# A change to a kernel

A Trainium2 kernel in raw Bass for eight cores. Each change is traced through the code before it is run; then its result is given, and at the end why.

## The inputs

From the reference program:

~~~python
D_MODEL = 1024
BATCH = 8
SEQ = 4096
DEPTH = 1
D_MIX = D_MODEL
D_A = D_MIX // 2
D_B = D_MIX - D_A
N_HEADS_A = 4
HEAD_DIM_A = D_A // N_HEADS_A
CHUNK = 128
POOL_WINDOWS = (2, 4, 8, 16)
N_POOL_GROUPS = len(POOL_WINDOWS)
POOL_GROUP_DIM = D_B // N_POOL_GROUPS
D_FF = 4 * D_MODEL
N_MOD = 6
EPS = 1e-6
def setup_inputs(seed: int = 0) -> dict:
    key = jax.random.key(seed)
    ks = jax.random.split(key, 20)
    f32 = jnp.float32
    nrm = lambda k, shape, scale: jax.random.normal(k, shape, f32) * scale
    return {
        "x": nrm(ks[0], (BATCH, SEQ, D_MODEL), 1.0),
        "c": nrm(ks[1], (BATCH, D_MODEL), 1.0),
        "w_ada": nrm(ks[2], (D_MODEL, N_MOD * D_MODEL), 0.5 * D_MODEL ** -0.5),
        "b_ada": nrm(ks[3], (N_MOD * D_MODEL,), 0.01),
        "norm1_pre": 1.0 + nrm(ks[4], (D_MODEL,), 0.02),
        "norm1_post": 1.0 + nrm(ks[5], (D_MODEL,), 0.02),
        "w_in": nrm(ks[6], (D_MODEL, 2 * D_A + D_B), D_MODEL ** -0.5),
        "w_spatial": nrm(ks[7], (N_HEADS_A, CHUNK, CHUNK), 0.5 * CHUNK ** -0.5),
        "b_spatial": 1.0 + nrm(ks[8], (N_HEADS_A, CHUNK), 0.02),
        "ln_v_gain": 1.0 + nrm(ks[9], (D_A,), 0.02),
        "ln_v_bias": nrm(ks[10], (D_A,), 0.02),
        "w_pool": nrm(ks[11], (N_POOL_GROUPS, POOL_GROUP_DIM, POOL_GROUP_DIM), POOL_GROUP_DIM ** -0.5),
        "b_pool": nrm(ks[12], (N_POOL_GROUPS, POOL_GROUP_DIM), 0.02),
        "pool_scale": 1.0 + nrm(ks[13], (D_B,), 0.02),
        "w_out": nrm(ks[14], (D_MIX, D_MODEL), D_MIX ** -0.5),
        "norm2_pre": 1.0 + nrm(ks[15], (D_MODEL,), 0.02),
        "norm2_post": 1.0 + nrm(ks[16], (D_MODEL,), 0.02),
        "w_fc1": nrm(ks[17], (DEPTH, D_MODEL, D_FF), D_MODEL ** -0.5)[0],
        "w_fc2": nrm(ks[18], (D_FF, D_MODEL), D_FF ** -0.5),
    }
~~~

## The kernel

This version passes the check below. Parts that the changes do not touch are left out, as marked.

~~~python
import contextlib
import numpy as np
import concourse.bass as bass
import concourse.mybir as mybir
from concourse.bass_utils import run_bass_kernel_spmd
F32 = mybir.dt.float32
BF16 = mybir.dt.bfloat16
I32 = mybir.dt.int32
AF = mybir.ActivationFunctionType
ALU = mybir.AluOpType
D = 1024
SEQ = 4096
T = 256
NJ = 32
EPS = 1e-6
C_C, C_N1, C_N2, C_LG, C_LB, C_BP, C_PS, C_RC = 0, 8, 16, 24, 28, 32, 36, 40
NCV = 40 + 64
G1, SH1, G2, SH2 = 32, 0, 40, 16
CH_COL = {0: 0, 1: 8, 3: 16, 4: 24}
MB = (6, 7)
FB = (4, 5)
class Count:
    def __init__(self, sem):
        self.sem = sem
        self.n = 0
    def up(self, ins):
        self.n += 1
        ins.then_inc(self.sem, 1)
    def wait(self, e):
        e.wait_ge(self.sem, self.n)
SEMS = (
    "l_cv", "l_g1", "l_g2", "l_bt", "l_ws", "l_mk", "l_id", "l_wp", "l_win0", "l_win1", "l_wout",
    "l_fc1_0", "l_fc1_1", "l_fc1_2", "l_fc1_3",
    "l_wa0", "l_wa1", "l_wa2", "l_ba0", "l_ba1", "l_x0", "l_x1", "l_x2", "st_x0", "st_x1", "st_x2",
    "f2p0", "f2p1", "f2p2", "f2w0", "f2w1", "f2w2", "f2r0", "f2r1", "f2r2",
    "p_mod", "p_brd", "p_bt", "p_tr", "p_z", "p_u", "p_v", "p_sp", "p_pool", "p_o", "p_fc1", "p_fc2",
    "a_th", "a_prod", "a_wsp", "a_sq1", "a_sq2", "a_h1", "a_h2", "a_t1", "a_t2", "a_z", "a_u", "a_vg", "a_vq",
    "a_sqm", "a_relu", "a_sqf",
    "d_sc", "d_acc", "d_row", "d_gp", "d_mc", "d_wm", "d_bt", "d_step", "d_r1", "d_r2", "d_h1", "d_h2", "d_t1",
    "d_t2", "d_zc", "d_diff", "d_rm", "d_ssms", "d_ssfs", "d_rf", "d_ad", "d_rv", "d_vn", "d_evs", "d_evp", "d_gm", "d_res", "d_gf", "d_resf",
    "g_init", "g_ya", "g_hid",
)
def build(NT=16):
    S_ = NT * T
    nc = bass.Bass("TRN2", target_bir_lowering=False)
    def dt_in(name, shape):
        return nc.dram_tensor(name, shape, F32, kind="ExternalInput").ap()
# ... lines 48 to 50 left out
    n2pb_d = dt_in("n2pb", [128, D])
    bspb_d = dt_in("bspb", [128, 512])
    mask_d = dt_in("mask", [128, 512])
    wspT_d = dt_in("wspT", [128, 512])
    ident_d = dt_in("ident", [128, 128])
    wpool_d = dt_in("wpool", [128, 512])
    bada_d = dt_in("bada", [1, 6144])
    wada_d = dt_in("wada", [128, 8 * 6144])
    win_d = dt_in("w_in", [128, 8 * 1536])
    wout_d = dt_in("w_out", [128, 8 * 1024])
    fc1_d = dt_in("w_fc1", [128, 8 * 4096])
    fc2_d = dt_in("w_fc2", [4096, D])
    out_d = nc.dram_tensor("out", [S_, D], F32, kind="ExternalOutput").ap()
    fc2s_d = nc.dram_tensor("fc2s", [4096, D], BF16, kind="Internal").ap()
    with contextlib.ExitStack() as st:
        def sb(name, shape, dt):
            return st.enter_context(nc.sbuf_tensor(name, shape, dt))
        w_in_sb = sb("w_in_sb", [128, 8, 1536], BF16)
# ... lines 69 to 72 left out
        wpool_sb = sb("wpool_sb", [128, 4, 128], BF16)
# ... lines 74 to 78 left out
        cv = sb("cv", [128, NCV], F32)
# ... lines 80 to 83 left out
        hP = sb("hP", [128, 2, 8, T], BF16)
        junk = sb("junk", [128, 4, 512], BF16)
        ubf = sb("ubf", [128, 4, T], BF16)
        vg = sb("vg", [128, 2, 512], F32)
        vn = sb("vn", [128, 2, 512], BF16)
        Z = sb("Z", [128, 4, 272], F32)
        pt = sb("pt", [128, 2, 272], F32)
        diff = sb("diff", [128, 4, T], BF16)
        tmpS = sb("tmpS", [128, 4, 128], F32)
        yT = sb("yT", [128, 8, T], BF16)
        tmp = sb("tmp", [128, 2, 512], F32)
        rl = sb("rl", [128, 2, 512], F32)
        hid = sb("hid", [128, 3, 512], BF16)
        ps = st.enter_context(nc.psum_tensor("ps", [128, 8, 512], F32))
        S = {n: st.enter_context(nc.semaphore(n)) for n in SEMS}
        def bank_bf(b):
            return ps[:, b, :].bitcast(BF16)
        def stg4(ti):
            return tmp[:, ti, :] if ti < 2 else vg[:, ti - 2, :]
        def xs(slot, s):
            return xb[:, slot, s * 1024:(s + 1) * 1024]
        top = [0]
        def smcol(n):
            a = top[0]
            top[0] += n
            assert top[0] <= 96
            return a
        c_th, c_hf, c_sc = smcol(8), smcol(8), smcol(8)
        c_ss1, c_ss2 = smcol(2), smcol(2)
        c_vs, c_vq, c_mean, c_msq, c_var = smcol(2), smcol(2), smcol(2), smcol(2), smcol(2)
        c_ssm, c_ssms, c_ssf, c_ssfs = smcol(2), smcol(1), smcol(4), smcol(2)
        k_1, k_v, k_m, k_2, k_f = smcol(8), smcol(8), smcol(4), smcol(8), smcol(8)
        r1, rv, r2, rf = (sm[:, k + 2:k + 4] for k in (k_1, k_v, k_2, k_f))
        rm = sm[:, k_m + 1:k_m + 2]
        scv = sm[:, c_sc:c_sc + 8]
        wada_v = wada_d.rearrange("p (b k c) -> p b k c", b=24, k=8)
        win_v = win_d.rearrange("p (k n) -> p k n", k=8)
        fc1_v = fc1_d.rearrange("p (k n) -> p k n", k=8)
        def wa_stage(b):
            return xb[:, b % 3, :].rearrange("p (k c) -> p k c", c=256)
        def rows2(dram, i):
            return dram[i * T:(i + 1) * T, :].rearrange("(s p) d -> p s d", p=128)
        def slab_rows(dram, q):
            return dram[q * 256:(q + 1) * 256, :].rearrange("(j p) n -> p j n", p=128)
        def slab_loads(sl, G):
            first = len([g for g in range(16) if g % 3 == sl and g <= G])
            later = len([g for g in range(16, G + 1) if g % 3 == sl])
            return first, later
# ... lines 132 to 145 left out
        def sp_x_load(e, i):
            if i >= 3:
                e.wait_ge(S["st_x%d" % (i % 3)], 16 * (i // 3))
            else:
                e.wait_ge(S["d_acc"], 22 + i)
            e.dma_start(out=xb[:, i % 3, :].rearrange("p (s d) -> p s d", s=2),
                        in_=rows2(x_d, i)).then_inc(S["l_x%d" % (i % 3)], 16)
        def sync_program(e):
            e.dma_start(out=cv[:], in_=cvec_d[:, :]).then_inc(S["l_cv"], 16)
            e.dma_start(out=gp1[:], in_=n1pb_d[:, :]).then_inc(S["l_g1"], 16)
            e.dma_start(out=gp2[:], in_=n2pb_d[:, :]).then_inc(S["l_g2"], 16)
            e.dma_start(out=Bt[:].rearrange("p h t -> p (h t)"), in_=bspb_d[:, :]).then_inc(S["l_bt"], 16)
            e.dma_start(out=vg[:, 0, :], in_=wspT_d[:, :]).then_inc(S["l_ws"], 16)
            e.dma_start(out=vg[:, 1, :], in_=mask_d[:, :]).then_inc(S["l_mk"], 16)
            for b in range(24):
                if b >= 3:
                    e.wait_ge(S["d_acc"], b - 2)
                e.dma_start(out=wa_stage(b), in_=wada_v[:, b, :, :]).then_inc(S["l_wa%d" % (b % 3)], 16)
                if b >= 2:
                    e.wait_ge(S["p_mod"], b - 1)
                e.dma_start(out=rl[0:1, b % 2, 0:256],
                            in_=bada_d[0:1, b * 256:(b + 1) * 256]).then_inc(S["l_ba%d" % (b % 2)], 16)
# ... lines 168 to 186 left out
        def pool_slab(e, G):
            if G >= 16:
                return
            sl = G % 3
            if G >= 3:
                e.wait_ge(S["p_fc2"], G - 2)
                e.wait_ge(S["f2w%d" % sl], 16 * (G // 3))
            e.dma_start(out=fc2buf[:, sl, :, :], in_=slab_rows(fc2_d, G)).then_inc(S["f2p%d" % sl], 16)
        def pool_mix(e, i, m):
            if m == 8:
                for s in range(2):
                    e.wait_ge(S["d_evs"], 2 * i + s + 1)
                    if s == 0:
                        e.wait_ge(S["a_u"], 2 * i + 2)
                        if i > 0:
                            e.wait_ge(S["p_o"], 4 * i)
                    e.tensor_tensor(out=yT[:, 0:4, s * 128:(s + 1) * 128], in0=tmpS[:],
                                    in1=ubf[:, :, s * 128:(s + 1) * 128], op=ALU.mult).then_inc(S["g_ya"], 1)
        def gpsimd_program(e):
            e.memset(ones[:], 1.0).then_inc(S["g_init"], 1)
            e.memset(Z[:, :, 0:16], 0.0).then_inc(S["g_init"], 1)
            e.dma_start(out=ident[:], in_=ident_d[:, :]).then_inc(S["l_id"], 16)
            e.dma_start(out=wpool_sb[:].rearrange("p g d -> p (g d)"), in_=wpool_d[:, :]).then_inc(S["l_wp"], 16)
            for hh in range(2):
                e.dma_start(out=w_in_sb[:, hh * 4:(hh + 1) * 4, :],
                            in_=win_v[:, hh * 4:(hh + 1) * 4, :]).then_inc(S["l_win%d" % hh], 16)
            e.wait_ge(S["p_mod"], 9)
            e.dma_start(out=w_out_sb[:], in_=wout_d.rearrange("p (k n) -> p k n", k=8)).then_inc(S["l_wout"], 16)
            for q in range(4):
                e.wait_ge(S["p_mod"], 13 + 4 * q if q < 3 else 24)
                e.dma_start(out=fc1_sb[:, 2 * q:2 * q + 2, :],
                            in_=fc1_v[:, 2 * q:2 * q + 2, :]).then_inc(S["l_fc1_%d" % q], 16)
# ... lines 219 to 237 left out
        def pe_transposes(e, n, act_h, dve_h, act_t, dve_t, i):
            for s in range(2):
                e.wait_ge(S[act_h] if s == 0 else S[dve_h], i + 1)
                if n == 1 and i > 0:
                    e.wait_ge(S["a_t2"] if s == 0 else S["d_t2"], i)
                if n == 2:
                    e.wait_ge(S["d_gm"], 4 * i + 4)
                for k in range(8):
                    ins = e.transpose(out=bank_bf(MB[s])[:, k * 128:(k + 1) * 128],
                                      in_=hbf[:, s, k * 128:(k + 1) * 128], identity=ident[:])
                ins.then_inc(S["p_tr"], 1)
        def pe_mix(e, i, m):
# ... lines 250 to 263 left out
            elif m == 6:
                for cp in range(2):
                    e.wait_ge(S["a_z"], 2 * i + cp + 1)
                    for cc in range(2):
                        c = cp * 2 + cc
                        for k in range(8):
                            ins = e.matmul(ps[:, MB[cp], cc * T:(cc + 1) * T], lhsT=w_in_sb[:, k, c * 128:(c + 1) * 128],
                                           rhs=hT[:, k, :], start=(k == 0), stop=(k == 7))
                    ins.then_inc(S["p_u"], 1)
                for s in range(2):
                    e.wait_ge(S["a_u"], 2 * i + s + 1)
                    for k in range(8):
                        ins = e.matmul(ps[:, MB[s], :], lhsT=hT[:, k, s * 128:(s + 1) * 128],
                                       rhs=w_in_sb[:, k, 512:1024], start=(k == 0), stop=(k == 7))
                    ins.then_inc(S["p_v"], 1)
            elif m == 8:
                for s in range(2):
                    e.wait_ge(S["d_vn"], 2 * i + s + 1)
                    e.wait_ge(S["a_vg"], 2 * i + s + 1)
                    for h in range(4):
                        ins = e.matmul(ps[:, MB[s], h * 128:(h + 1) * 128], lhsT=vn[:, s, h * 128:(h + 1) * 128],
                                       rhs=wsp_sb[:, h, :], start=True, stop=True)
                    ins.then_inc(S["p_sp"], 1)
            elif m == 9:
                e.wait_ge(S["d_diff"], i + 1)
                for gp_ in range(2):
                    e.wait_ge(S["d_evs"], 2 * i + gp_ + 1)
                    for gg in range(2):
                        g = gp_ * 2 + gg
                        ins = e.matmul(ps[:, MB[gp_], gg * T:(gg + 1) * T], lhsT=wpool_sb[:, g, :], rhs=diff[:, g, :],
                                       start=True, stop=True)
                    ins.then_inc(S["p_pool"], 1)
            elif m in (10, 11):
                s = m - 10
                if s == 0:
                    e.wait_ge(S["g_ya"], 2 * i + 2)
                    e.wait_ge(S["d_evp"], 2 * i + 2)
                for hf in range(2):
                    if s == 1:
                        e.wait_ge(S["d_gm"], 4 * i + hf + 1)
                    for k in range(8):
                        ins = e.matmul(ps[:, MB[hf], :], lhsT=yT[:, k, s * 128:(s + 1) * 128],
                                       rhs=w_out_sb[:, k, hf * 512:(hf + 1) * 512], start=(k == 0), stop=(k == 7))
                    ins.then_inc(S["p_o"], 1)
            elif m == 15:
                pe_transposes(e, 2, "a_h2", "d_h2", "a_t2", "d_t2", i)
# ... lines 310 to 327 left out
        def tensor_program(e):
            e.wait_ge(S["g_init"], 1)
            for b in range(24):
# ... lines 331 to 337 left out
                e.matmul(ps[0:1, pr, 0:256], lhsT=ones[0:1, 0:1], rhs=rl[0:1, b % 2, 0:256],
                         start=False, stop=True).then_inc(S["p_mod"], 1)
                e.wait_ge(S["d_row"], b + 1)
                chunk = b // 4
# ... lines 342 to 347 left out
                else:
                    col0 = CH_COL[chunk] + (b % 4) * 2
                    for q in range(2):
                        ins = e.matmul(ps[:, 0, col0 + q:col0 + q + 1], lhsT=tmp[0:1, b % 2, q * 128:(q + 1) * 128],
                                       rhs=ones[0:1, 0:1], start=True, stop=True)
                ins.then_inc(S["p_brd"], 1)
            e.wait_ge(S["d_wm"], 1)
            e.matmul(ps[:, 1, :], lhsT=ones[:, :], rhs=vg[:, 0, :], start=True, stop=True).then_inc(S["p_bt"], 1)
            e.wait_ge(S["l_id"], 16)
            e.wait_ge(S["l_wp"], 16)
            e.wait_ge(S["l_win0"], 16)
            e.wait_ge(S["l_win1"], 16)
            e.wait_ge(S["l_wout"], 16)
            e.wait_ge(S["a_wsp"], 1)
            e.wait_ge(S["d_mc"], 3)
            e.wait_ge(S["d_bt"], 1)
# ... lines 364 to 389 left out
        def act_norm_h(e, i, r_ready, r_ap, done):
            e.wait_ge(S[r_ready], i + 1)
            if done == "a_h2" or i > 0:
                e.wait_ge(S["p_tr"], 4 * i + (2 if done == "a_h2" else 0))
            e.activation(out=hbf[:, 0, :], in_=xs(i % 3, 0), func=AF.Identity, scale=r_ap[:, 0:1]).then_inc(S[done], 1)
        def act_norm_t(e, i, n, gcol, shcol, done):
            e.wait_ge(S["p_tr"], 4 * i + 2 * n - 1)
            for k in range(8):
                ins = e.activation(out=hP[:, i % 2, k, 0:128], in_=bank_bf(MB[0])[:, k * 128:(k + 1) * 128],
                                   func=AF.Identity, scale=mc[:, gcol + k:gcol + k + 1], bias=mc[:, shcol + k:shcol + k + 1])
            ins.then_inc(S[done], 1)
        def act_mix(e, i, m):
# ... lines 402 to 410 left out
                act_norm_h(e, i, "d_r1", r1, "a_h1")
            elif m == 4:
                act_norm_t(e, i, 1, G1, SH1, "a_t1")
            elif m == 5:
                if i > 0:
                    e.wait_ge(S["d_zc"], i)
                    e.wait_ge(S["d_diff"], i)
                for gp_ in range(2):
                    e.wait_ge(S["p_z"], 2 * i + gp_ + 1)
                    e.activation(out=Z[:, 2 * gp_:2 * gp_ + 2, 16:272],
                                 in_=ps[:, MB[gp_], :].rearrange("p (g t) -> p g t", g=2),
                                 func=AF.Identity).then_inc(S["a_z"], 1)
            elif m == 6:
                for cp in range(2):
                    e.wait_ge(S["p_u"], 2 * i + cp + 1)
                    if i > 0:
                        e.wait_ge(S["g_ya"], 2 * i)
                    e.activation(out=ubf[:, 2 * cp:2 * cp + 2, :].rearrange("p c t -> p (c t)"), in_=ps[:, MB[cp], :],
                                 func=AF.Gelu_apprx_tanh).then_inc(S["a_u"], 1)
                for s in range(2):
                    e.wait_ge(S["p_v"], 2 * i + s + 1)
                    if i == 0:
                        e.wait_ge(S["a_wsp"], 1)
                        e.wait_ge(S["p_bt"], 1)
                    elif s == 0:
                        e.wait_ge(S["d_res"], 4 * i)
                        if i > 1:
                            e.wait_ge(S["d_resf"], 4 * (i - 1))
                    e.activation(out=vg[:, s, :], in_=ps[:, MB[s], :], func=AF.Gelu_apprx_tanh,
                                 accum_out=sm[:, c_vs + s:c_vs + s + 1]).then_inc(S["a_vg"], 1)
                    e.wait_ge(S["a_vg"], 2 * i + s + 1)
                    e.activation(out=junk[:, 2 + s, :], in_=vg[:, s, :], func=AF.Square,
                                 accum_out=sm[:, c_vq + s:c_vq + s + 1]).then_inc(S["a_vq"], 1)
            elif m in (10, 11):
                s = m - 10
                for hf in range(2):
                    n = 4 * i + 2 * s + hf
                    e.wait_ge(S["p_o"], n + 1)
                    if s == 1 and hf == 0:
                        e.wait_ge(S["d_ssms"], 2 * i + 1)
                    e.activation(out=junk[:, 2 + hf, :], in_=ps[:, MB[hf], :], func=AF.Square,
                                 accum_out=sm[:, c_ssm + hf:c_ssm + hf + 1]).then_inc(S["a_sqm"], 1)
            elif m == 13:
                for s in range(2):
                    e.wait_ge(S["d_res"], 4 * i + 2 * s + 2)
                    if s == 1:
                        e.wait_ge(S["a_sq2"], 2 * i + 1)
                    e.activation(out=junk[:, 0:2, :].rearrange("p a c -> p (a c)"), in_=xs(slot, s), func=AF.Square,
                                 accum_out=sm[:, c_ss2 + s:c_ss2 + s + 1]).then_inc(S["a_sq2"], 1)
            elif m == 14:
                act_norm_h(e, i, "d_r2", r2, "a_h2")
            elif m == 15:
                act_norm_t(e, i, 2, G2, SH2, "a_t2")
        def scalar_program(e):
            e.wait_ge(S["l_cv"], 16)
            e.activation(out=sm[:, c_th:c_th + 8], in_=cv[:, C_C:C_C + 8], func=AF.Tanh, scale=0.5).then_inc(S["a_th"], 1)
            e.wait_ge(S["d_sc"], 2)
            for b in range(24):
# ... lines 469 to 497 left out
        def dve_rstd(e, step, src, c0, n, inv_d, ready):
            vv, r = sm[:, c0:c0 + n], sm[:, c0 + n:c0 + 2 * n]
            t, u = sm[:, c0 + 2 * n:c0 + 3 * n], sm[:, c0 + 3 * n:c0 + 4 * n]
            step.up(e.tensor_scalar(out=vv, in0=src, scalar1=inv_d, scalar2=EPS, op0=ALU.mult, op1=ALU.add))
            step.wait(e)
            step.up(e.tensor_scalar(out=r.bitcast(I32), in0=vv.bitcast(I32), scalar1=-0.5, scalar2=1597463007.0,
                                    op0=ALU.mult, op1=ALU.add))
            for it in range(2):
                step.wait(e)
                step.up(e.tensor_tensor(out=t, in0=r, in1=r, op=ALU.mult))
                step.wait(e)
                step.up(e.scalar_tensor_tensor(out=u, in0=t, scalar=-0.5, in1=vv, op0=ALU.mult, op1=ALU.mult))
                step.wait(e)
                ins = e.scalar_tensor_tensor(out=r, in0=u, scalar=1.5, in1=r, op0=ALU.add, op1=ALU.mult)
                if it == 0:
                    step.up(ins)
                else:
                    ins.then_inc(S[ready], 1)
        def dve_norm_h(e, i, r_ready, r_ap, done):
            e.wait_ge(S[r_ready], i + 1)
            if done == "d_h2" or i > 0:
                e.wait_ge(S["p_tr"], 4 * i + (2 if done == "d_h2" else 0))
            e.tensor_scalar(out=hbf[:, 1, :], in0=xs(i % 3, 1), scalar1=r_ap[:, 1:2], scalar2=None,
                            op0=ALU.mult).then_inc(S[done], 1)
        def dve_norm_t(e, i, n, gcol, shcol, done):
            e.wait_ge(S["p_tr"], 4 * i + 2 * n)
            for k in range(8):
                ins = e.tensor_scalar(out=hP[:, i % 2, k, 128:256], in0=bank_bf(MB[1])[:, k * 128:(k + 1) * 128],
                                      scalar1=mc[:, gcol + k:gcol + k + 1], scalar2=mc[:, shcol + k:shcol + k + 1],
                                      op0=ALU.mult, op1=ALU.add)
            ins.then_inc(S[done], 1)
        def dve_pooling(e, step, i, g):
            m = g + 1
            w = 1 << m
            src = Z[:, g, :]
            if g < 2:
                e.wait_ge(S["a_z"], 2 * i + 1)
            else:
                e.wait_ge(S["a_z"], 2 * i + 2)
            for k in range(m):
                lo = (1 << (k + 1)) - 1
                sh = 1 << k
                dst = pt[:, k % 2, :]
                step.wait(e)
                step.up(e.tensor_tensor(out=dst[:, lo:272], in0=src[:, lo:272], in1=src[:, lo - sh:272 - sh], op=ALU.add))
                src = dst
            step.wait(e)
            if g == 0 and i > 0:
                e.wait_ge(S["p_pool"], 2 * i)
            ins = e.scalar_tensor_tensor(out=diff[:, g, :], in0=src[:, 16:272], scalar=1.0 / w, in1=Z[:, g, 16:272],
                                         op0=ALU.mult, op1=ALU.subtract)
            if i == 0:
                step.up(ins)
                oth = pt[:, m % 2, 0:16]
                step.wait(e)
                step.up(e.tensor_tensor(out=oth, in0=src[:, 16:32], in1=cv[:, C_RC + 16 * g:C_RC + 16 * g + 16],
                                        op=ALU.mult))
                step.wait(e)
                ins = e.tensor_tensor(out=diff[:, g, 0:16], in0=oth, in1=Z[:, g, 16:32], op=ALU.subtract)
            if g == 3:
                ins.then_inc(S["d_diff"], 1)
            else:
                step.up(ins)
        def dve_mix(e, step, i, m):
            slot = i % 3
            if m == 1:
                e.wait_ge(S["a_sq1"], 2 * i + 2)
                dve_rstd(e, step, sm[:, c_ss1:c_ss1 + 2], k_1, 2, 1.0 / D, "d_r1")
            elif m == 3:
                dve_norm_h(e, i, "d_r1", r1, "d_h1")
            elif m == 4:
                dve_norm_t(e, i, 1, G1, SH1, "d_t1")
            elif m == 5:
                if i > 0:
                    e.wait_ge(S["d_diff"], i)
                    e.tensor_copy(out=Z[:, :, 0:16], in_=Z[:, :, 256:272]).then_inc(S["d_zc"], 1)
                    e.wait_ge(S["d_zc"], i)
            elif m == 6:
                dve_pooling(e, step, i, 0)
                dve_pooling(e, step, i, 1)
                mean, msq, var = sm[:, c_mean:c_mean + 2], sm[:, c_msq:c_msq + 2], sm[:, c_var:c_var + 2]
                e.wait_ge(S["a_vg"], 2 * i + 2)
                step.up(e.tensor_scalar(out=mean, in0=sm[:, c_vs:c_vs + 2], scalar1=1.0 / 512, scalar2=None, op0=ALU.mult))
                step.wait(e)
                step.up(e.tensor_tensor(out=msq, in0=mean, in1=mean, op=ALU.mult))
                step.wait(e)
                e.wait_ge(S["a_vq"], 2 * i + 2)
                step.up(e.scalar_tensor_tensor(out=var, in0=sm[:, c_vq:c_vq + 2], scalar=1.0 / 512, in1=msq,
                                               op0=ALU.mult, op1=ALU.subtract))
                step.wait(e)
                dve_rstd(e, step, var, k_v, 2, 1.0, "d_rv")
                e.wait_ge(S["d_rv"], i + 1)
                for s in range(2):
                    if i > 0:
                        e.wait_ge(S["p_sp"], 2 * i)
                    e.tensor_scalar(out=vn[:, s, :], in0=vg[:, s, :], scalar1=sm[:, c_mean + s:c_mean + s + 1],
                                    scalar2=rv[:, s:s + 1], op0=ALU.subtract, op1=ALU.mult).then_inc(S["d_vn"], 1)
            elif m == 7:
                dve_pooling(e, step, i, 2)
                dve_pooling(e, step, i, 3)
            elif m == 8:
                for s in range(2):
                    e.wait_ge(S["p_sp"], 2 * i + s + 1)
                    if 2 * i + s > 0:
                        e.wait_ge(S["g_ya"], 2 * i + s)
                    for h in range(4):
                        ins = e.scalar_tensor_tensor(out=tmpS[:, h, :], in0=ps[:, MB[s], h * 128:(h + 1) * 128],
                                                     scalar=cv[:, C_LG + h:C_LG + h + 1], in1=Bt[:, h, :],
                                                     op0=ALU.mult, op1=ALU.add)
                    ins.then_inc(S["d_evs"], 1)
            elif m == 9:
                for gp_ in range(2):
                    e.wait_ge(S["p_pool"], 2 * i + gp_ + 1)
                    if i > 0:
                        e.wait_ge(S["p_o"], 4 * i)
                    for gg in range(2):
                        g = gp_ * 2 + gg
                        ins = e.tensor_scalar(out=yT[:, 4 + g, :], in0=ps[:, MB[gp_], gg * T:(gg + 1) * T],
                                              scalar1=cv[:, C_BP + g:C_BP + g + 1], scalar2=cv[:, C_PS + g:C_PS + g + 1],
                                              op0=ALU.add, op1=ALU.mult)
                    ins.then_inc(S["d_evp"], 1)
            elif m in (10, 11):
                s = m - 10
                for hf in range(2):
                    ti = 2 * s + hf
                    e.wait_ge(S["a_sqm"], 4 * i + ti + 1)
                    if ti == 0 and i > 0:
                        e.wait_ge(S["d_res"], 4 * i)
                        if i > 1:
                            e.wait_ge(S["d_resf"], 4 * (i - 1))
                    if ti == 2:
                        e.wait_ge(S["d_vn"], 2 * i + 2)
                    e.tensor_tensor(out=stg4(ti), in0=ps[:, MB[hf], :], in1=gp1[:, hf * 512:(hf + 1) * 512],
                                    op=ALU.mult).then_inc(S["d_gm"], 1)
                if s == 1:
                    e.wait_ge(S["d_res"], 4 * i + 2)
                e.tensor_tensor(out=sm[:, c_ssms:c_ssms + 1], in0=sm[:, c_ssm:c_ssm + 1],
                                in1=sm[:, c_ssm + 1:c_ssm + 2], op=ALU.add).then_inc(S["d_ssms"], 1)
                e.wait_ge(S["d_ssms"], 2 * i + s + 1)
                dve_rstd(e, step, sm[:, c_ssms:c_ssms + 1], k_m, 1, 1.0 / D, "d_rm")
                e.wait_ge(S["d_rm"], 2 * i + s + 1)
                for hf in range(2):
                    ti = 2 * s + hf
                    xh = xs(slot, s)[:, hf * 512:(hf + 1) * 512]
                    e.wait_ge(S["d_gm"], 4 * i + ti + 1)
                    e.scalar_tensor_tensor(out=xh, in0=stg4(ti), scalar=rm[:, 0:1], in1=xh,
                                           op0=ALU.mult, op1=ALU.add).then_inc(S["d_res"], 1)
            elif m == 13:
                e.wait_ge(S["a_sq2"], 2 * i + 2)
                dve_rstd(e, step, sm[:, c_ss2:c_ss2 + 2], k_2, 2, 1.0 / D, "d_r2")
            elif m == 14:
                dve_norm_h(e, i, "d_r2", r2, "d_h2")
            elif m == 15:
                dve_norm_t(e, i, 2, G2, SH2, "d_t2")
        def vector_program(e):
            step = Count(S["d_step"])
            e.wait_ge(S["a_th"], 1)
            e.tensor_scalar(out=sm[:, c_hf:c_hf + 8], in0=sm[:, c_th:c_th + 8], scalar1=1.0, scalar2=0.5,
                            op0=ALU.add, op1=ALU.mult).then_inc(S["d_sc"], 1)
            e.wait_ge(S["d_sc"], 1)
            e.wait_ge(S["l_cv"], 16)
            e.tensor_tensor(out=scv, in0=sm[:, c_hf:c_hf + 8], in1=cv[:, C_C:C_C + 8], op=ALU.mult).then_inc(S["d_sc"], 1)
            gates = 0
            for b in range(24):
# ... lines 662 to 678 left out
                if chunk in (2, 5):
                    gp = gp1 if chunk == 2 else gp2
                    cols = slice((b % 4) * 256, (b % 4) * 256 + 256)
                    e.wait_ge(S["p_brd"], b + 1)
                    e.wait_ge(S["l_g1"] if chunk == 2 else S["l_g2"], 16)
                    e.tensor_tensor(out=gp[:, cols], in0=ps[:, 6 + b % 2, 0:256], in1=gp[:, cols],
                                    op=ALU.mult).then_inc(S["d_gp"], 1)
            e.wait_ge(S["p_brd"], 24)
            e.tensor_copy(out=mc[:, 0:32], in_=ps[:, 0, 0:32]).then_inc(S["d_mc"], 1)
            e.wait_ge(S["d_mc"], 1)
            e.scalar_tensor_tensor(out=mc[:, 32:40], in0=mc[:, 8:16], scalar=1.0, in1=cv[:, C_N1:C_N1 + 8],
                                   op0=ALU.add, op1=ALU.mult).then_inc(S["d_mc"], 1)
            e.scalar_tensor_tensor(out=mc[:, 40:48], in0=mc[:, 24:32], scalar=1.0, in1=cv[:, C_N2:C_N2 + 8],
                                   op0=ALU.add, op1=ALU.mult).then_inc(S["d_mc"], 1)
            e.wait_ge(S["l_ws"], 16)
            e.wait_ge(S["l_mk"], 16)
            e.tensor_tensor(out=vg[:, 0, :], in0=vg[:, 0, :], in1=vg[:, 1, :], op=ALU.mult).then_inc(S["d_wm"], 1)
            e.wait_ge(S["p_bt"], 1)
            e.wait_ge(S["l_bt"], 16)
            for h in range(4):
                ins = e.scalar_tensor_tensor(out=Bt[:, h, :], in0=ps[:, 1, h * 128:(h + 1) * 128],
                                             scalar=cv[:, C_LB + h:C_LB + h + 1], in1=Bt[:, h, :],
                                             op0=ALU.mult, op1=ALU.add)
            ins.then_inc(S["d_bt"], 1)
            e.wait_ge(S["d_bt"], 1)
            e.wait_ge(S["d_mc"], 3)
            e.wait_ge(S["d_gp"], 8)
            for m in range(1, 16):
                dve_mix(e, step, 0, m)
            for i in range(NT):
                for jp in range(16):
                    if i + 1 < NT:
                        dve_mix(e, step, i + 1, jp)
                for b_ in range(4):
                    e.wait_ge(S["a_sqf"], 4 * i + b_ + 1)
                    if b_ == 0:
                        e.wait_ge(S["d_res"], 4 * min(i + 2, NT))
                    hf = b_ % 2
                    e.tensor_tensor(out=stg4(b_), in0=ps[:, b_, :], in1=gp2[:, hf * 512:(hf + 1) * 512],
                                    op=ALU.mult).then_inc(S["d_gf"], 1)
                ssf = sm[:, c_ssf:c_ssf + 4].rearrange("p (s h) -> p s h", h=2)
                e.tensor_tensor(out=sm[:, c_ssfs:c_ssfs + 2], in0=ssf[:, :, 0], in1=ssf[:, :, 1],
# ... lines 721 to 732 left out
            def _(e):
                tensor_program(e)
            @block.scalar
            def _(e):
                scalar_program(e)
            @block.vector
            def _(e):
                vector_program(e)
            @block.gpsimd
            def _(e):
                gpsimd_program(e)
            @block.sync
            def _(e):
                sync_program(e)
    return nc
def _host_inputs(inputs, NT=16):
    f = lambda a: np.ascontiguousarray(np.asarray(a, dtype=np.float32))
    S = NT * T
    x = f(inputs["x"])
    c = f(inputs["c"])
    pmaj = lambda w: np.ascontiguousarray(f(w).reshape(8, 128, -1).transpose(1, 0, 2).reshape(128, -1))
    col = lambda v, n: np.ascontiguousarray(f(v).reshape(n, 128).T)
    rc = np.zeros((4, 16), np.float32)
    for g in range(4):
        w = 2 << g
        for t in range(16):
            rc[g, t] = 1.0 / min(t + 1, w)
    shared = {
        "n1pb": np.ascontiguousarray(np.broadcast_to(f(inputs["norm1_post"])[None, :], (128, D))),
        "n2pb": np.ascontiguousarray(np.broadcast_to(f(inputs["norm2_post"])[None, :], (128, D))),
        "bspb": np.ascontiguousarray(np.broadcast_to(f(inputs["b_spatial"]).reshape(1, 512), (128, 512))),
        "mask": np.ascontiguousarray(np.tile(np.triu(np.ones((128, 128), np.float32)), (1, 4))),
        "wspT": np.ascontiguousarray(f(inputs["w_spatial"]).transpose(2, 0, 1).reshape(128, 512)),
        "ident": np.eye(128, dtype=np.float32),
        "wpool": np.ascontiguousarray(f(inputs["w_pool"]).transpose(1, 0, 2).reshape(128, 512)),
        "bada": f(inputs["b_ada"]).reshape(1, 6144),
        "wada": np.ascontiguousarray(f(inputs["w_ada"]).reshape(8, 128, 24, 256).transpose(1, 2, 0, 3).reshape(128, -1)),
        "w_in": pmaj(inputs["w_in"]),
        "w_out": pmaj(inputs["w_out"]),
        "w_fc1": pmaj(inputs["w_fc1"]),
        "w_fc2": f(inputs["w_fc2"]),
    }
    in_maps = []
    for b in range(x.shape[0]):
# ... lines 777 to 790 left out
def kernel(**inputs):
    in_maps = _host_inputs(inputs, 16)
    nc = build(16)
    res = run_bass_kernel_spmd(nc, in_maps, core_ids=list(range(len(in_maps))))
    return np.stack([np.asarray(r["out"], dtype=np.float32) for r in res.results], axis=0)
~~~

## The check

Each version is built for the chip and then run in the instruction-level simulator with its race detector on. The run must end, and the outputs must be finite and agree with the reference within bounds. A version can fail by a data race, a semaphore race, a deadlock, NaN or inf, wrong values, a read of memory that it has not written, or a refusal by the build. The simulator fills memory that was never written with NaN and refuses most reads of bytes that still belong to an earlier tile.

## Change 1, to the kernel above

~~~diff
--- before.py
+++ after.py
@@ -13,8 +13,8 @@
 T = 256
 NJ = 32
 EPS = 1e-6
-C_C, C_N1, C_N2, C_LG, C_LB, C_BP, C_PS, C_RC = 0, 8, 16, 24, 28, 32, 36, 40
-NCV = 40 + 64
+C_C, C_N1, C_N2, C_LG, C_LB, C_BP, C_PS, C_RC, C_BB = 0, 8, 16, 24, 28, 32, 36, 40, 104
+NCV = 40 + 64 + 4
 G1, SH1, G2, SH2 = 32, 0, 40, 16
 CH_COL = {0: 0, 1: 8, 3: 16, 4: 24}
 MB = (6, 7)
@@ -29,15 +29,15 @@
     def wait(self, e):
         e.wait_ge(self.sem, self.n)
 SEMS = (
-    "l_cv", "l_g1", "l_g2", "l_bt", "l_ws", "l_mk", "l_id", "l_wp", "l_win0", "l_win1", "l_wout",
+    "l_cv", "l_g1", "l_g2", "l_bt", "l_ws", "l_mk", "l_id", "l_wp", "l_win0", "l_win1", "l_wzT", "l_psb", "l_wout",
     "l_fc1_0", "l_fc1_1", "l_fc1_2", "l_fc1_3",
     "l_wa0", "l_wa1", "l_wa2", "l_ba0", "l_ba1", "l_x0", "l_x1", "l_x2", "st_x0", "st_x1", "st_x2",
     "f2p0", "f2p1", "f2p2", "f2w0", "f2w1", "f2w2", "f2r0", "f2r1", "f2r2",
-    "p_mod", "p_brd", "p_bt", "p_tr", "p_z", "p_u", "p_v", "p_sp", "p_pool", "p_o", "p_fc1", "p_fc2",
+    "p_mod", "p_brd", "p_bt", "p_tr", "p_z", "p_u", "p_v", "p_sp", "p_fold", "p_o", "p_fc1", "p_fc2",
     "a_th", "a_prod", "a_wsp", "a_sq1", "a_sq2", "a_h1", "a_h2", "a_t1", "a_t2", "a_z", "a_u", "a_vg", "a_vq",
     "a_sqm", "a_relu", "a_sqf",
     "d_sc", "d_acc", "d_row", "d_gp", "d_mc", "d_wm", "d_bt", "d_step", "d_r1", "d_r2", "d_h1", "d_h2", "d_t1",
-    "d_t2", "d_zc", "d_diff", "d_rm", "d_ssms", "d_ssfs", "d_rf", "d_ad", "d_rv", "d_vn", "d_evs", "d_evp", "d_gm", "d_res", "d_gf", "d_resf",
+    "d_t2", "d_zc", "d_yb", "d_fold", "d_bb", "d_rm", "d_ssms", "d_ssfs", "d_rf", "d_ad", "d_rv", "d_vn", "d_evs", "d_gm", "d_res", "d_gf", "d_resf",
     "g_init", "g_ya", "g_hid",
 )
 def build(NT=16):
@@ -54,9 +54,11 @@
     wspT_d = dt_in("wspT", [128, 512])
     ident_d = dt_in("ident", [128, 128])
     wpool_d = dt_in("wpool", [128, 512])
+    wzT_d = dt_in("wzT", [128, 4096])
+    psb_d = dt_in("psb", [128, 512])
     bada_d = dt_in("bada", [1, 6144])
     wada_d = dt_in("wada", [128, 8 * 6144])
-    win_d = dt_in("w_in", [128, 8 * 1536])
+    win_d = dt_in("w_in", [128, 8 * 1024])
     wout_d = dt_in("w_out", [128, 8 * 1024])
     fc1_d = dt_in("w_fc1", [128, 8 * 4096])
     fc2_d = dt_in("w_fc2", [4096, D])
@@ -88,7 +90,6 @@
         vn = sb("vn", [128, 2, 512], BF16)
         Z = sb("Z", [128, 4, 272], F32)
         pt = sb("pt", [128, 2, 272], F32)
-        diff = sb("diff", [128, 4, T], BF16)
         tmpS = sb("tmpS", [128, 4, 128], F32)
         yT = sb("yT", [128, 8, T], BF16)
         tmp = sb("tmp", [128, 2, 512], F32)
@@ -116,6 +117,7 @@
         r1, rv, r2, rf = (sm[:, k + 2:k + 4] for k in (k_1, k_v, k_2, k_f))
         rm = sm[:, k_m + 1:k_m + 2]
         scv = sm[:, c_sc:c_sc + 8]
+        wzT = hP[:].rearrange("p a k t -> p (a k t)").rearrange("p (g d) -> p g d", g=4)
         wada_v = wada_d.rearrange("p (b k c) -> p b k c", b=24, k=8)
         win_v = win_d.rearrange("p (k n) -> p k n", k=8)
         fc1_v = fc1_d.rearrange("p (k n) -> p k n", k=8)
@@ -157,6 +159,7 @@
             e.dma_start(out=Bt[:].rearrange("p h t -> p (h t)"), in_=bspb_d[:, :]).then_inc(S["l_bt"], 16)
             e.dma_start(out=vg[:, 0, :], in_=wspT_d[:, :]).then_inc(S["l_ws"], 16)
             e.dma_start(out=vg[:, 1, :], in_=mask_d[:, :]).then_inc(S["l_mk"], 16)
+            e.dma_start(out=tmpS[:].rearrange("p g d -> p (g d)"), in_=psb_d[:, :]).then_inc(S["l_psb"], 16)
             for b in range(24):
                 if b >= 3:
                     e.wait_ge(S["d_acc"], b - 2)
@@ -207,8 +210,9 @@
             e.memset(Z[:, :, 0:16], 0.0).then_inc(S["g_init"], 1)
             e.dma_start(out=ident[:], in_=ident_d[:, :]).then_inc(S["l_id"], 16)
             e.dma_start(out=wpool_sb[:].rearrange("p g d -> p (g d)"), in_=wpool_d[:, :]).then_inc(S["l_wp"], 16)
+            e.dma_start(out=hP[:].rearrange("p a k t -> p (a k t)"), in_=wzT_d[:, :]).then_inc(S["l_wzT"], 16)
             for hh in range(2):
-                e.dma_start(out=w_in_sb[:, hh * 4:(hh + 1) * 4, :],
+                e.dma_start(out=w_in_sb[:, hh * 4:(hh + 1) * 4, 0:1024],
                             in_=win_v[:, hh * 4:(hh + 1) * 4, :]).then_inc(S["l_win%d" % hh], 16)
             e.wait_ge(S["p_mod"], 9)
             e.dma_start(out=w_out_sb[:], in_=wout_d.rearrange("p (k n) -> p k n", k=8)).then_inc(S["l_wout"], 16)
@@ -284,20 +288,11 @@
                         ins = e.matmul(ps[:, MB[s], h * 128:(h + 1) * 128], lhsT=vn[:, s, h * 128:(h + 1) * 128],
                                        rhs=wsp_sb[:, h, :], start=True, stop=True)
                     ins.then_inc(S["p_sp"], 1)
-            elif m == 9:
-                e.wait_ge(S["d_diff"], i + 1)
-                for gp_ in range(2):
-                    e.wait_ge(S["d_evs"], 2 * i + gp_ + 1)
-                    for gg in range(2):
-                        g = gp_ * 2 + gg
-                        ins = e.matmul(ps[:, MB[gp_], gg * T:(gg + 1) * T], lhsT=wpool_sb[:, g, :], rhs=diff[:, g, :],
-                                       start=True, stop=True)
-                    ins.then_inc(S["p_pool"], 1)
-            elif m in (10, 11):
-                s = m - 10
+            elif m in (9, 10):
+                s = m - 9
                 if s == 0:
                     e.wait_ge(S["g_ya"], 2 * i + 2)
-                    e.wait_ge(S["d_evp"], 2 * i + 2)
+                    e.wait_ge(S["d_yb"], 4 * i + 4)
                 for hf in range(2):
                     if s == 1:
                         e.wait_ge(S["d_gm"], 4 * i + hf + 1)
@@ -353,8 +348,17 @@
                 ins.then_inc(S["p_brd"], 1)
             e.wait_ge(S["d_wm"], 1)
             e.matmul(ps[:, 1, :], lhsT=ones[:, :], rhs=vg[:, 0, :], start=True, stop=True).then_inc(S["p_bt"], 1)
+            e.wait_ge(S["l_wzT"], 16)
+            e.wait_ge(S["l_wp"], 16)
+            for k in range(8):
+                if k >= 2:
+                    e.wait_ge(S["d_fold"], 4 * (k - 1))
+                for g in range(4):
+                    ins = e.matmul(ps[:, 2 + k % 2, g * 128:(g + 1) * 128], lhsT=wzT[:, g, k * 128:(k + 1) * 128],
+                                   rhs=wpool_sb[:, g, :], start=True, stop=True)
+                ins.then_inc(S["p_fold"], 1)
             e.wait_ge(S["l_id"], 16)
-            e.wait_ge(S["l_wp"], 16)
+            e.wait_ge(S["d_fold"], 32)
             e.wait_ge(S["l_win0"], 16)
             e.wait_ge(S["l_win1"], 16)
             e.wait_ge(S["l_wout"], 16)
@@ -414,7 +418,7 @@
             elif m == 5:
                 if i > 0:
                     e.wait_ge(S["d_zc"], i)
-                    e.wait_ge(S["d_diff"], i)
+                    e.wait_ge(S["d_yb"], 4 * i)
                 for gp_ in range(2):
                     e.wait_ge(S["p_z"], 2 * i + gp_ + 1)
                     e.activation(out=Z[:, 2 * gp_:2 * gp_ + 2, 16:272],
@@ -441,8 +445,8 @@
                     e.wait_ge(S["a_vg"], 2 * i + s + 1)
                     e.activation(out=junk[:, 2 + s, :], in_=vg[:, s, :], func=AF.Square,
                                  accum_out=sm[:, c_vq + s:c_vq + s + 1]).then_inc(S["a_vq"], 1)
-            elif m in (10, 11):
-                s = m - 10
+            elif m in (9, 10):
+                s = m - 9
                 for hf in range(2):
                     n = 4 * i + 2 * s + hf
                     e.wait_ge(S["p_o"], n + 1)
@@ -450,14 +454,14 @@
                         e.wait_ge(S["d_ssms"], 2 * i + 1)
                     e.activation(out=junk[:, 2 + hf, :], in_=ps[:, MB[hf], :], func=AF.Square,
                                  accum_out=sm[:, c_ssm + hf:c_ssm + hf + 1]).then_inc(S["a_sqm"], 1)
-            elif m == 13:
+            elif m == 12:
                 for s in range(2):
                     e.wait_ge(S["d_res"], 4 * i + 2 * s + 2)
                     if s == 1:
                         e.wait_ge(S["a_sq2"], 2 * i + 1)
                     e.activation(out=junk[:, 0:2, :].rearrange("p a c -> p (a c)"), in_=xs(slot, s), func=AF.Square,
                                  accum_out=sm[:, c_ss2 + s:c_ss2 + s + 1]).then_inc(S["a_sq2"], 1)
-            elif m == 14:
+            elif m == 13:
                 act_norm_h(e, i, "d_r2", r2, "a_h2")
             elif m == 15:
                 act_norm_t(e, i, 2, G2, SH2, "a_t2")
@@ -529,35 +533,41 @@
         def dve_pooling(e, step, i, g):
             m = g + 1
             w = 1 << m
+            bias = cv[:, C_BB + g:C_BB + g + 1]
             src = Z[:, g, :]
-            if g < 2:
-                e.wait_ge(S["a_z"], 2 * i + 1)
-            else:
-                e.wait_ge(S["a_z"], 2 * i + 2)
+            e.wait_ge(S["a_z"], 2 * i + (1 if g < 2 else 2))
+            if g > 0:
+                e.wait_ge(S["d_yb"], 4 * i + g)
             for k in range(m):
                 lo = (1 << (k + 1)) - 1
                 sh = 1 << k
                 dst = pt[:, k % 2, :]
                 step.wait(e)
-                step.up(e.tensor_tensor(out=dst[:, lo:272], in0=src[:, lo:272], in1=src[:, lo - sh:272 - sh], op=ALU.add))
+                if k < m - 1:
+                    step.up(e.tensor_tensor(out=dst[:, lo:272], in0=src[:, lo:272], in1=src[:, lo - sh:272 - sh],
+                                            op=ALU.add))
+                else:
+                    step.up(e.scalar_tensor_tensor(out=dst[:, lo:272], in0=src[:, lo:272], scalar=bias,
+                                                   in1=src[:, lo - sh:272 - sh], op0=ALU.add, op1=ALU.add))
                 src = dst
             step.wait(e)
-            if g == 0 and i > 0:
-                e.wait_ge(S["p_pool"], 2 * i)
-            ins = e.scalar_tensor_tensor(out=diff[:, g, :], in0=src[:, 16:272], scalar=1.0 / w, in1=Z[:, g, 16:272],
-                                         op0=ALU.mult, op1=ALU.subtract)
+            if i > 0:
+                e.wait_ge(S["p_o"], 4 * i)
+            ins = e.scalar_tensor_tensor(out=yT[:, 4 + g, :], in0=Z[:, g, 16:272], scalar=-1.0 * w, in1=src[:, 16:272],
+                                         op0=ALU.mult, op1=ALU.add)
             if i == 0:
                 step.up(ins)
                 oth = pt[:, m % 2, 0:16]
                 step.wait(e)
-                step.up(e.tensor_tensor(out=oth, in0=src[:, 16:32], in1=cv[:, C_RC + 16 * g:C_RC + 16 * g + 16],
-                                        op=ALU.mult))
-                step.wait(e)
-                ins = e.tensor_tensor(out=diff[:, g, 0:16], in0=oth, in1=Z[:, g, 16:32], op=ALU.subtract)
-            if g == 3:
-                ins.then_inc(S["d_diff"], 1)
-            else:
-                step.up(ins)
+                step.up(e.scalar_tensor_tensor(out=oth, in0=src[:, 16:32], scalar=bias,
+                                               in1=cv[:, C_RC + 16 * g:C_RC + 16 * g + 16],
+                                               op0=ALU.subtract, op1=ALU.mult))
+                step.wait(e)
+                step.up(e.scalar_tensor_tensor(out=oth, in0=Z[:, g, 16:32], scalar=-1.0 * w, in1=oth,
+                                               op0=ALU.mult, op1=ALU.add))
+                step.wait(e)
+                ins = e.tensor_scalar(out=yT[:, 4 + g, 0:16], in0=oth, scalar1=bias, scalar2=None, op0=ALU.add)
+            ins.then_inc(S["d_yb"], 1)
         def dve_mix(e, step, i, m):
             slot = i % 3
             if m == 1:
@@ -569,7 +579,7 @@
                 dve_norm_t(e, i, 1, G1, SH1, "d_t1")
             elif m == 5:
                 if i > 0:
-                    e.wait_ge(S["d_diff"], i)
+                    e.wait_ge(S["d_yb"], 4 * i)
                     e.tensor_copy(out=Z[:, :, 0:16], in_=Z[:, :, 256:272]).then_inc(S["d_zc"], 1)
                     e.wait_ge(S["d_zc"], i)
             elif m == 6:
@@ -605,19 +615,8 @@
                                                      scalar=cv[:, C_LG + h:C_LG + h + 1], in1=Bt[:, h, :],
                                                      op0=ALU.mult, op1=ALU.add)
                     ins.then_inc(S["d_evs"], 1)
-            elif m == 9:
-                for gp_ in range(2):
-                    e.wait_ge(S["p_pool"], 2 * i + gp_ + 1)
-                    if i > 0:
-                        e.wait_ge(S["p_o"], 4 * i)
-                    for gg in range(2):
-                        g = gp_ * 2 + gg
-                        ins = e.tensor_scalar(out=yT[:, 4 + g, :], in0=ps[:, MB[gp_], gg * T:(gg + 1) * T],
-                                              scalar1=cv[:, C_BP + g:C_BP + g + 1], scalar2=cv[:, C_PS + g:C_PS + g + 1],
-                                              op0=ALU.add, op1=ALU.mult)
-                    ins.then_inc(S["d_evp"], 1)
-            elif m in (10, 11):
-                s = m - 10
+            elif m in (9, 10):
+                s = m - 9
                 for hf in range(2):
                     ti = 2 * s + hf
                     e.wait_ge(S["a_sqm"], 4 * i + ti + 1)
@@ -642,10 +641,10 @@
                     e.wait_ge(S["d_gm"], 4 * i + ti + 1)
                     e.scalar_tensor_tensor(out=xh, in0=stg4(ti), scalar=rm[:, 0:1], in1=xh,
                                            op0=ALU.mult, op1=ALU.add).then_inc(S["d_res"], 1)
-            elif m == 13:
+            elif m == 12:
                 e.wait_ge(S["a_sq2"], 2 * i + 2)
                 dve_rstd(e, step, sm[:, c_ss2:c_ss2 + 2], k_2, 2, 1.0 / D, "d_r2")
-            elif m == 14:
+            elif m == 13:
                 dve_norm_h(e, i, "d_r2", r2, "d_h2")
             elif m == 15:
                 dve_norm_t(e, i, 2, G2, SH2, "d_t2")
@@ -695,12 +694,23 @@
             e.tensor_tensor(out=vg[:, 0, :], in0=vg[:, 0, :], in1=vg[:, 1, :], op=ALU.mult).then_inc(S["d_wm"], 1)
             e.wait_ge(S["p_bt"], 1)
             e.wait_ge(S["l_bt"], 16)
+            e.tensor_tensor(out=cv[:, C_BB:C_BB + 4], in0=cv[:, C_BP:C_BP + 4], in1=cv[:, C_PS:C_PS + 4],
+                            op=ALU.mult).then_inc(S["d_bb"], 1)
+            e.wait_ge(S["l_psb"], 16)
+            for k in range(8):
+                e.wait_ge(S["p_fold"], k + 1)
+                for g in range(4):
+                    e.scalar_tensor_tensor(out=w_in_sb[:, k, 1024 + g * 128:1024 + (g + 1) * 128],
+                                           in0=ps[:, 2 + k % 2, g * 128:(g + 1) * 128], scalar=1.0 / (2 << g),
+                                           in1=tmpS[:, g, :], op0=ALU.mult, op1=ALU.mult).then_inc(S["d_fold"], 1)
             for h in range(4):
                 ins = e.scalar_tensor_tensor(out=Bt[:, h, :], in0=ps[:, 1, h * 128:(h + 1) * 128],
                                              scalar=cv[:, C_LB + h:C_LB + h + 1], in1=Bt[:, h, :],
                                              op0=ALU.mult, op1=ALU.add)
             ins.then_inc(S["d_bt"], 1)
             e.wait_ge(S["d_bt"], 1)
+            e.wait_ge(S["d_bb"], 1)
+            e.wait_ge(S["d_fold"], 32)
             e.wait_ge(S["d_mc"], 3)
             e.wait_ge(S["d_gp"], 8)
             for m in range(1, 16):
@@ -756,7 +766,7 @@
     for g in range(4):
         w = 2 << g
         for t in range(16):
-            rc[g, t] = 1.0 / min(t + 1, w)
+            rc[g, t] = w / min(t + 1, w)
     shared = {
         "n1pb": np.ascontiguousarray(np.broadcast_to(f(inputs["norm1_post"])[None, :], (128, D))),
         "n2pb": np.ascontiguousarray(np.broadcast_to(f(inputs["norm2_post"])[None, :], (128, D))),
@@ -767,7 +777,9 @@
         "wpool": np.ascontiguousarray(f(inputs["w_pool"]).transpose(1, 0, 2).reshape(128, 512)),
         "bada": f(inputs["b_ada"]).reshape(1, 6144),
         "wada": np.ascontiguousarray(f(inputs["w_ada"]).reshape(8, 128, 24, 256).transpose(1, 2, 0, 3).reshape(128, -1)),
-        "w_in": pmaj(inputs["w_in"]),
+        "w_in": pmaj(np.asarray(inputs["w_in"])[:, :1024]),
+        "wzT": np.ascontiguousarray(f(inputs["w_in"])[:, 1024:].T.reshape(4, 128, 1024).transpose(1, 0, 2).reshape(128, 4096)),
+        "psb": np.ascontiguousarray(np.broadcast_to(f(inputs["pool_scale"])[None, :], (128, 512))),
         "w_out": pmaj(inputs["w_out"]),
         "w_fc1": pmaj(inputs["w_fc1"]),
         "w_fc2": f(inputs["w_fc2"]),
~~~

### Trace

1. The hunks, in order.
- Constants: `C_BB` = 104, `NCV` = 108, so `cv` grows by 4 columns.
- `SEMS`: adds `l_wzT`, `l_psb`, `p_fold`, `d_yb`, `d_fold`, `d_bb`; drops `p_pool`, `d_diff`, `d_evp`.
- Inputs: `wzT` [128,4096], `psb` [128,512]; `w_in` shrinks to 8*1024.
- `diff` is removed; `wzT` becomes a view of `hP`.
- Sync: loads `psb` into `tmpS`. Gpsimd: loads `wzT` into `hP`, and `w_in_sb` columns 0:1024 only.
- PE mix: old m 9 removed, output matmuls move to m 9, 10. PE setup: fold matmuls into banks 2, 3.
- ACT: m 5 waits `d_yb`; stages shift to 9, 10, 12, 13.
- DVE: pooling writes `yT[:, 4+g]`; m 9 removed; stages shift; setup writes `C_BB` columns and the `w_in_sb` fold.
- Host: `rc` times w, the split of `w_in`, `wzT`, `psb`.

2. Algebra. Old: z = h·Wz, diff = mean − z, y = (diff·Wp + b)·ps. New z' = h·(Wz·Wp·ps/w), with b·ps = bb. Main range: the last window add gives sum' + bb, then `scalar=-1.0 * w` times Z plus that. Since sum'/w-scaled equals mean contribution and w·z' equals z contribution, y = sum' − w·z' + bb. Correct. For i = 0, first 16: (src − bb)·rc − w·z' + bb, rc = w/min(t+1,w); sum'·w/min is the true mean part. Correct.

3. Is the bias added once per element? Among the window adds it enters only at k = m−1. For g = 0, m = 1, k = 0 is the last. Yes. Bias is a [128,1] fp32 column; `b_pool` is laid out by `C_BP + g`, per output dim on partitions, matching the transposed Z where the partition is now the output dim d. The fold column block 1024+g*128 is lhsT in the z matmul, whose printed lines are left out, but Z's group g was those columns before.

4. Fold matmul. `wzT[:, g, k*128:(k+1)*128]` has partition = inner channel c of group g, free = model row k*128+p. lhsT.T @ rhs gives [model row, d] = sum over c of Wz[row, c]·wpool[c, g, d]. `wpool` is transposed (1,0,2): c on partitions, g, d. Agrees with the old use as lhsT (out[d,t] = sum c wpool[c,d] diff[c,t]). Host `wzT`: `[:,1024:].T` is [512,1024], reshaped (4,128,1024), transposed to (128,4,1024). Agrees. `psb` broadcasts over partitions, free index g*128+d. Agrees. `w_in[:, :1024]` through `pmaj` gives 8×1024, and `win_v` rearranges with k=8, so n=1024, matching the destination.

5. Bytes of `hP`: [128,2,8,256] bf16 is 4096 elements, equal to 4·1024. The cast fp32 to bf16 is issued from gpsimd, which the Trainium skill says is the only issuer that may cast. `tmpS` is fp32 and `psb` fp32, so the sync DMA does not cast. One 128-partition DMA; descriptors are few.

6. Who else touches `hP` before the fold is read? First writes are `act_norm_t` at m 4 of tile 0, after `p_tr`, which comes after PE's transposes, after PE waits `d_fold` 32; matmuls feeding it have completed by then. The setup's own use of `hP`: the adaLN loop stages in `xb`, and casting scratch is in left-out scalar lines; the shown lines name `hP` only there. Products of `a_prod` sit in unseen lines 469-497; nothing shown places them in `hP`.

7. Could `tmpS` be used in the setup? `tmpS` is written at m 8 by DVE, after its own fold reads and `d_fold` 32. Left-out setup lines 662-678 could use accumulators; `tmp` is printed for the rows. No printed line conflicts with `tmpS`. gpsimd's read of it comes after `d_evs`.

8. PSUM banks 2, 3 at fold time. Printed setup uses bank 0 (mc columns), 1 (Bt), `pr` (unseen), 6 + b%2 for gates. Does the `p_mod` row bank `pr` possibly equal 2 or 3? Its consumer raises `d_row`, and PE waits `d_row` b+1 each trip, so by b = 23 all row reads have ended. Banks 2, 3 are then free whatever `pr` is. FC2's use of banks 0-3 comes after setup.
Fold ping-pong: k = 2 waits `d_fold` 4 (k=0's four reads), k = 7 waits 24, six slabs 0..5, so bank 3 slab 5 is read. DVE waits `p_fold` k+1. The Trainium skill states that a matmul semaphore fires at completion and that matmuls complete in order, so the last group's increment covers four. Each group `start=True` on disjoint columns of one bank, stop at once: nothing accumulates, so clearing bits is harmless.

9. Deadlock in setup: DVE order is `d_wm`, wait `p_bt`, `l_bt`, `C_BB`, `l_psb`, fold loop, Bt, `d_bt`. PE: `d_wm`, `p_bt`, fold with `d_fold`, then `d_bt` later. PE's `p_fold` 1, 2 need only loads; DVE at k=0 gives 4. It progresses: PE k=7 needs 24, DVE k=5 needs `p_fold` 6. No cycle. `l_wzT` is queued on gpsimd before any `p_mod` wait. Bank 1 is held until the Bt read; PE next touches it after `d_bt`.

10. `C_BB` write: the sync DMA brings `cv`. `NCV` is 108; is `cvec_d` declared with `NCV` (lines 48-50) and does the host fill (lines 777-790) allocate by `NCV`? Those are left out. If both use `NCV` the load covers cols 104-107 with the host array's content and DVE overwrites after `l_cv`. DVE waited `l_cv` early. In the host, a concatenation of fixed blocks would give 104 columns against 108; the name `NCV` exists to size it, and no printed line says otherwise. `bias` readers come after `d_bb` 1, on the same engine.

11. Race: fold write into `w_in_sb` columns 1024-1535 against the DMA of 0:1024. Disjoint bytes. PE's read waits `d_fold` 32 by DVE and `l_win*`. DVE fold output is bf16 to SBUF, input one PSUM tensor and one SBUF tensor: legal.

12. `d_yb` counting: each pooling raises it once; per tile 4. `g > 0` waits 4i+g: prior group done, protecting `pt` reuse, since the final op of the previous group reads `pt` (`oth` or `src`). For g = 0, i > 0: previous g = 3 covered by DVE's m 5 wait `d_yb` 4i. When i = 0 the first op raises `step`, only the last raises `d_yb`; and the next `step.wait` orders the overlapping `yT` 0:16 writes (two step waits follow). Good.
Is `oth` = `pt[:, m%2]` distinct from `src` = `pt[:, (m-1)%2]`? Yes. `oth` in-place as in1 and out elementwise: fine. Older data in `oth` buffer was read by the k=m−1 add, whose step was waited.

13. `yT` WAR: pooling waits `p_o` 4i before writing `yT[:,4+g]`. PE's `p_o` for tile i−1 totals 4i. This wait moved from m 9 to m 6; is there a cycle? DVE at m 6 of tile i comes after DVE's m 9, 10 of tile i−1, which needed `a_sqm` 4i and hence `p_o` 4i. No cycle.
RAW: PE m 9 waits `d_yb` 4i+4, raised by DVE m 7, before `d_evs` at m 8. Met.

14. MB bank protection. Old m 9 pool matmuls waited `d_evs`, and output matmuls waited `d_evp` for MB. Now the output matmul writes MB[0], MB[1] where `p_sp` data was read by DVE with `d_evs`. PE waits `g_ya` 2i+2, raised by gpsimd after `d_evs` 2i+s+1 for s=0,1, so it covers both reads. Transitive and complete.
`bf16` of `Z` for the next tile: MB reuse at m 5 by PE (unseen lines 250-263) depends on earlier `d_gm` and transposes, unchanged.

15. `Z` WAR: ACT m 5 waits `d_yb` 4i, and `d_zc`; the last Z reader of each group raises or precedes `d_yb`. For i=1, group g's earlier Z reads are step-waited. Good.

16. Moved stages. Order of m values per engine: m 11 now empty, 12 sq2, 13 h2, 15 transposes. How do other engines interleave per jp? PE has fc1/fc2 work of tile i between mix steps in left-out lines. Each engine shifts by the same amount: 10, 11 to 9, 10; 13, 14 to 12, 13; 15 stays. Producers in DVE m 10 (`d_res`) still precede ACT m 12, and `d_r2` (DVE m 12) precedes both m 13 stages. Transposes at 15 wait `a_h2`, `d_h2` and `d_gm` 4i+4. The FC interleave is not printed, but the relative stage order between engines is unchanged, so no new backward wait appears in the printed lines.

17. Is setup scratch hidden in `hP`, correcting the openness of step 6? The `w_out` and `fc1` loads wait on `p_mod` thresholds, while `w_in_sb` loads at once. No printed line puts scratch in `hP` or `tmpS`.

18. Uninitialised reads: `pt` at step k reads from lo − sh = 2^k − 1, exactly the previous lower bound. `Z[:, :, 0:16]` is memset by gpsimd as an input with zeros, and `bias` is not in Z, so the tail copy at m 5 carries plain z'. `src[:, 16:32]` is written. Nothing is read unwritten.

19. Precision: Wz and Wp are bf16, products accumulate in fp32 and round once to bf16 in `w_in_sb`; the old path rounded `diff` to bf16 instead. Sum and w·z' are fp32 before the one bf16 write to `yT`. Errors are of the old size. Space falls: `diff` frees 2048 bytes per partition against 16 added.

20. Weighing: no printed line yields a failure. The riskiest new access is the `wzT` overlay on `hP`, closed for its later writers by PE's `e.wait_ge(S["d_fold"], 32)` ahead of the first transposes; the removed `d_evp` guard on the MB banks is closed by `g_ya` 2i+2. The residue is the left-out `cvec` sizing and setup scratch. A pass is forecast.

Verdict before the run: it passes the check (chance of passing: 83 in 100).

### Result

The version passed the check.

## Why change 1 passed

A near version failed with a data race:

~~~text
RaceCondition: Single-core race (core 0)
WRITE(pt) without proper synchronization with prior op READ(pt) which is DVE instruction #274, but this WRITE is only synchronized with DVE instructions through #273.
Prior Instruction I-12748 : DVE TensorScalarPtr out=[dt.bfloat16@yT_set+1024:[[2048, 128], [1, 256]]] in=[dt.float32@Z_set+16:[[1088, 128], [1, 256]], -2, dt.float32@pt_set+16:[[544, 128], [1, 256]]] op0=AluOpType.mult reverse0=False op1=AluOpType.add reverse1=False apply_transpose=False is_tensor_scalar_addr=False is_scalar_tensor_tensor=True is_tensor_tensor_scan=False negate_second_output=False  update:S[d_yb]++1
[cut]
~~~

From that version to this one:

~~~diff
--- before.py
+++ after.py
@@ -537,4 +537,6 @@
             src = Z[:, g, :]
             e.wait_ge(S["a_z"], 2 * i + (1 if g < 2 else 2))
+            if g > 0:
+                e.wait_ge(S["d_yb"], 4 * i + g)
             for k in range(m):
                 lo = (1 << (k + 1)) - 1
~~~

The near version broke at `pt`, the scratch that all four pooling groups share. A group's last operation may still read `pt` when the next group's first add writes `pt[:, 0, :]`.

The change makes that last operation raise `d_yb`, while `step.wait(e)` before each add counts only `step`. So for g = 0 with i > 0, `step.wait(e)` at the next group's first add does not cover that reader. In this version `if g > 0: e.wait_ge(S["d_yb"], 4 * i + g)` does. For g = 0 with i > 0, `e.wait_ge(S["d_yb"], 4 * i)` in DVE's m 5 does the same.

The near version lacked the first wait. Its message names the reader: output `yT_set+1024` is 4 × 256, so g = 0; the scalar -2 is w = 2; the direct `d_yb` update means i > 0. The write was synchronised through #273, the reader is #274. The write itself is not printed; by the code, the next write of `pt[:, 0, :]` after that reader is g = 1's first add.

The rule comes from the message: a DVE write needs a wait (or an explicit drain) that covers the prior reader, on the same engine too. The old kernel raised `step` for g = 0, 1 and 2 by `step.up(ins)`, which the next `step.wait(e)` covered; g = 3 raised `d_diff`, awaited at m 5.

The trace in hindsight. Step 12 decided it: it names the guard and the `pt` reader. Step 20 nevertheless called the `hP` overlay the riskiest access.

False words:
- Step 12, "was read by the k=m−1 add": for g = 0 that add reads `Z`, not `pt`.
- Step 6, "the shown lines name `hP` only there": `dve_norm_t` also writes `hP[:, i % 2, k, 128:256]`.
- Step 14, "`bf16` of `Z`": `Z` is `F32`.

Steps 3, 6, 7, 8, 10, 14, 16 and 17 rested in part on left-out lines. The pass settles, for the simulator, that the `cv` width, the `hP` and `tmpS` scratch and the stage order gave no fault. The chip is not run.

To carry over. When a change moves an operation's increment from a shared step counter to its own semaphore, check that the next writer of any scratch it reads waits on that new semaphore, or has another wait or an explicit drain that covers that reader, even on the same engine.
